# A change to a kernel

A Trainium2 kernel in Tile. Each change is traced through the code before it is run; then its result is given, and at the end why.

## The inputs

From the reference program:

~~~python
D_MODEL = 2048
BATCH = 1
SEQ = 256
DEPTH = 1
N_HEADS = 16
QK_NOPE_DIM = 128
ROPE_DIM = 64
V_HEAD_DIM = 128
Q_LORA_RANK = 512
KV_LORA_RANK = 512
MLA_WIDTH = N_HEADS * V_HEAD_DIM
CONV_WIDTH = D_MODEL
CONV_K = 3
ROPE_THETA = 10000.0
RMS_EPS = 1e-6
BLOCK_Q = 128
IN_SPLIT = [
    Q_LORA_RANK,
    KV_LORA_RANK,
    ROPE_DIM,
    MLA_WIDTH,
    CONV_WIDTH,
    CONV_WIDTH,
    CONV_WIDTH,
    CONV_WIDTH,
    D_MODEL,
    D_MODEL,
]
IN_TOTAL = sum(IN_SPLIT)
CHUNK = 64
N_META = 16
Q_BLOCK = 128
N_BRANCH = 2
BRANCH_WIDTH = D_MODEL // 2
HD_A = 128
H_A = BRANCH_WIDTH // HD_A
KV_A = H_A // 2
ROT_A = HD_A // 4
H_IDX = D_MODEL // 128
D_IDX = 64
ROT_IDX = D_IDX // 4
TOPK_MAX = 256
DK_B = 128
H_B = BRANCH_WIDTH // DK_B
DV_B = BRANCH_WIDTH // H_B
ROPE_THETA_2 = 500000.0
EPS = 1e-6
N_IN = sum(SPLIT_SIZES)
_drawn_inputs = setup_inputs
def setup_inputs(seed=0):
    out = dict(first_inputs(seed))
    for name, value in second_inputs(seed + 1).items():
        if name != "x":
            out[name + "_2"] = value
    return out
def setup_inputs(seed=0):
    import zlib
    import numpy as np
    out = dict(_drawn_inputs(seed))
    spreads = {}
    factors = {'q_a_norm_g': 8.0,
     'kv_a_norm_g': 8.0,
     'post_norm_g': 3.682,
     'hgrn_lb_logits_2': 8.0,
     'norm_g_2': 5.945,
     'q_norm_g_2': 8.0,
     'k_norm_g_2': 8.0,
     'idx_k_norm_g_2': 8.0,
     'hgrn_out_norm_g_2': 8.0}
    for name, (base, spread) in spreads.items():
        noise = np.random.default_rng([zlib.crc32(name.encode()), seed]).standard_normal(out[name].shape)
        drawn = base * np.exp(spread * noise) if base else spread * noise
        out[name] = __import__('jax').numpy.asarray(drawn.astype(out[name].dtype))
    for name, factor in factors.items():
        out[name] = (out[name] * factor).astype(out[name].dtype)
    return out
~~~

## The kernel

This version passes the check below. Parts that the changes do not touch are left out, as marked.

~~~python
from contextlib import ExitStack
import numpy as np
import concourse.bass as bass
import concourse.tile as tile
from concourse import mybir
import concourse._compat as _compat
def _warn_once_fixed(msg, *args, **kwargs):
    kwargs.pop("level", None)
    pass
_compat.warn_once_per_call_stack = _warn_once_fixed
_compat.log.warn_once_per_call_stack = _warn_once_fixed
try:
    import concourse.bass as _b
# ... lines 14 to 21 left out
OP = mybir.AluOpType
PSUM = bass.MemoryType.PSUM
EPS = 1e-6
T = 256
NM = 16
TK = T + NM
# ... lines 28 to 34 left out
def _plan():
    A = np.arange
    seq = []
    def full(key, w, c0):
        seq.append((key, w, 0, 2048, A(c0, c0 + 128)))
    def quarters(key, w, cols):
        for q in range(4):
            seq.append(((key, q), w, 512 * q, 512, cols))
    quarters("q_a", "w_in", A(512))
    for t in range(4):
        full(("c_kv", t), "w_in", 512 + 128 * t)
    seq.append(("k_rope", "w_in", 0, 2048, np.concatenate([1024 + _ROPE] * 2)))
    def conv(f):
        full(("c_in", f), "w_in", 3136 + 128 * f)
        full(("c_gate", f), "w_in", 7232 + 128 * f)
    def attn(g):
        heads = range(4 * g, 4 * g + 4)
        a = [(("kn", g), "w_kv_b", np.concatenate([A(h * 256, h * 256 + 128) for h in heads])),
             (("qn", g), "w_q_b", np.concatenate([A(h * 192, h * 192 + 128) for h in heads]))]
        if g % 2 == 0:
            a.append((("qr", g // 2), "w_q_b",
                      np.concatenate([h * 192 + 128 + _ROPE for h in range(4 * g, 4 * g + 8)])))
        a.append((("v", g), "w_kv_b", np.concatenate([A(h * 256 + 128, h * 256 + 256) for h in heads])))
        return [(k, w, 0, 512, c) for k, w, c in a]
    for f in range(2):
        conv(f)
    f = 2
    for g in range(4):
        for j, b in enumerate(attn(g)):
            seq.append(b)
            if j % 2 == 1 and f < 16:
                conv(f)
                f += 1
        conv(f)
        f += 1
    while f < 16:
        conv(f)
        f += 1
    for f in range(16):
        full(("b_gate", f), "w_in", 5184 + 128 * f)
        full(("z_conv", f), "w_in", 9280 + 128 * f)
    for f in range(16):
        full(("g_conv", f), "w_in", 13376 + 128 * f)
        full(("o_conv", f), "w_o_conv", 128 * f)
    for h in range(16):
        full(("z_mla", h), "w_in", 1088 + 128 * h)
    for f in range(16):
        full(("g_mla", f), "w_in", 11328 + 128 * f)
        full(("o_mla", f), "w_o_mla", 128 * f)
    for f in range(16):
        full(("out1", f), "w_out", 128 * f)
    kiw = np.concatenate([A(4096, 4176), A(4096, 4144)])
    quarters("kiq", "w_in_2", np.concatenate([kiw, A(3072, 3072 + 384)]))
    for t in range(3, 8):
        full(("q_i", t), "w_in_2", 3072 + 128 * t)
    for h in range(4):
        full(("k_a", h), "w_in_2", 1024 + 128 * h)
    for h in range(8):
        full(("q2", h), "w_in_2", 128 * h)
    for h in range(4):
        full(("v_a", h), "w_in_2", 1536 + 128 * h)
    def head(h):
        full(("f_b", h), "w_in_2", 5200 + 128 * h)
        full(("q_b", h), "w_in_2", 4176 + 128 * h)
        full(("i_b", h), "w_in_2", 6224 + 128 * h)
        full(("z_b", h), "w_in_2", 7248 + 128 * h)
    for h in range(6):
        head(h)
    for h in range(8):
        full(("z_a", h), "w_in_2", 2048 + 128 * h)
    for n in range(2):
        for j in range(8):
            for u in range(2):
                full(("gate", n, 2 * j + u), "w_in_2", 8272 + 2048 * n + 128 * (2 * j + u))
            seq.append((("branch", n, j), "w_branch_2", 1024 * n, 1024, A(256 * j, 256 * j + 256)))
            if n == 0 and j < 2:
                head(6 + j)
    for f in range(16):
        full(("out2", f), "w_out_2", 128 * f)
    return seq
PLAN = _plan()
NCH = len(PLAN)
_VEC = {}
_n = 0
for _k, _w in (("pre_g", 16), ("post_g", 16), ("g2", 16), ("cw0", 16), ("cw1", 16), ("cw2", 16), ("qa_g", 4),
               ("kva_g", 4), ("lb0", 8), ("lb1", 8), ("qn_g", 1), ("kn_g", 1), ("hg", 1), ("ik_g", 1), ("qn_gs", 1), ("kn_gs", 1), ("ik_gs", 1)):
    _VEC[_k] = slice(_n, _n + _w)
# ... lines 122 to 125 left out
for _k, _w in (("ident", 128), ("ones", 128), ("mask", 384), ("inv", 1), ("sign", 1)):
    _CST[_k] = slice(_n, _n + _w)
    _n += _w
NCST = _n
def _constants():
# ... lines 131 to 138 left out
    tabs = np.zeros((4, 128, TK), np.float32)
    pos = np.arange(TK).astype(np.float32)
    for i, (rd, size) in enumerate(((32, 128), (16, 64))):
        inv = (500000.0 ** (-np.arange(0, rd, 2) / rd)).astype(np.float32)
        ang = inv[:, None] * pos[None]
        cs = np.ones((size, TK), np.float32)
        sn = np.zeros((size, TK), np.float32)
# ... lines 146 to 151 left out
    for j in range(7):
        B = 1 << j
        t = np.array([b * 2 * B + B + o for b in range(64 // B) for o in range(B)])
        m = (s[:, None] // (2 * B) == t[None] // (2 * B)) & (s[:, None] % (2 * B) < B)
        lev[:, j] = np.tile(m, (1, 2))
# ... lines 157 to 162 stand in the diff
        self.done = {}
        self.credit = 0.0
        self.now = 0
    def add(self, cost, fn, *args, after=()):
        self.q.append((cost, fn, args, after))
    def mark(self, key):
        self.done[key] = self.now
    def pop(self, late=True):
        for n, (cost, fn, args, after) in enumerate(self.q[:8]):
            if all(k in self.done and (late or self.done[k] < self.now) for k in after):
                self.q.pop(n)
                self.credit -= cost
                fn(*args)
                self.mark((fn.__name__,) + args[:2])
                return True
        return False
    def run(self, budget):
        self.credit = min(self.credit + budget, budget)
        while self.credit > 0 and self.q and self.pop(False):
            pass
    def need(self, key):
        while key not in self.done:
            assert self.q and self.pop(), key
def body(ctx, tc, a):
    nc = tc.nc
# ... lines 188 to 197 stand in the diff
        return fpool.tile([128, cols], F32, name="w", tag="w", bufs=5)
    def col(n, rows=128):
        return fpool.tile([rows, n], F32, name="c", tag="c", bufs=12)
    def acc_bank():
        return ppool.tile([128, 512], F32, name="mm", tag="mm", bufs=4)
    def side_bank():
        return ppool.tile([128, 512], F32, name="sd", tag="sd", bufs=4)
    vec = const.tile([128, NVEC], F32, name="vec")
    A.dma_start(vec, a["vec"])
    cst = const.tile([128, NCST], F32, name="cst")
    eps = const.tile([128, 1], F32, name="eps")
    V.memset(eps, EPS)
    def vc(key, j=0, rows=128):
        return vec[:rows, _VEC[key].start + j:_VEC[key].start + j + 1]
# ... lines 212 to 218 stand in the diff
        return wpool.tile([128, 2048], dt, name="raw", tag="raw", bufs=RAW)
    def w_dma(i):
        raw[i] = raw_tile()
        nc.sync.dma_start(raw[i], a["wts"][i])
    def pump():
        while loads and state["live"] + loads[0][0] <= RAW:
# ... lines 225 to 234 stand in the diff
            lo[i] = wpool.tile([128, 2048], F32R, name="lo", tag="lo", bufs=3)
        s = slice(p * 2048 // n, (p + 1) * 2048 // n)
        V.tensor_sub(lo[i][:, s], raw[i][:, s], hi[i][:, s].bitcast(F32))
        if p == n - 1:
            del raw[i]
            state["live"] -= 1
# ... lines 241 to 252 stand in the diff
        def put(self, src, sl=slice(None), scale=None):
            if scale is None:
                A.activation(self.h[:, sl], src, AF.Copy)
                V.tensor_sub(self.l[:, sl], src, self.h[:, sl].bitcast(F32))
            else:
                A.activation(self.h[:, sl], src, AF.Copy, scale=scale)
                V.scalar_tensor_tensor(self.l[:, sl], src, scale, self.h[:, sl].bitcast(F32),
                                       op0=OP.mult, op1=OP.subtract)
            return self
    def mm3(ps, i, ws, x, xs, first, last):
        wh, wl = hi[i][:, ws], lo[i][:, ws]
        PE.matmul(ps, wh, x.h[:, xs], start=first, stop=False)
        PE.matmul(ps, wh, x.l[:, xs], start=False, stop=False)
        PE.matmul(ps, wl, x.h[:, xs], start=False, stop=last)
    def mm_full(i, xs_list, sl=slice(0, T), half=None):
        ps = acc_bank()[:, :sl.stop - sl.start]
        nk = len(xs_list)
        for k in range(nk):
            if k == nk // 2 and half is not None:
                half()
            mm3(ps, i, slice(128 * k, 128 * k + 128), xs_list[k], sl, k == 0, k == nk - 1)
        return ps
    def mm_cols(i, xs_list, o, ncol):
        ps = acc_bank()[:, :T]
        nk = len(xs_list)
        for k in range(nk):
            mm3(ps, i, slice(ncol * k + 128 * o, ncol * k + 128 * o + 128), xs_list[k], slice(0, T),
                k == 0, k == nk - 1)
        return ps
    def rsqrt(out, v, y, u):
        A.activation(y, v, AF.Sqrt)
        V.reciprocal(y, y)
        V.tensor_mul(u, v, y)
        V.tensor_mul(u, u, y)
        V.tensor_scalar(u, u, -0.5, 1.5, op0=OP.mult, op1=OP.add)
        V.tensor_mul(out, y, u)
    side = _Side()
    H1, XR = [], []
    xin = {}
    rr = {}
    def x_dma(k):
        xin[k] = fine()
        nc.sync.dma_start(xin[k], a["xT"][:, 256 * k:256 * k + 256])
    def x_split(k):
        H1.append(Split().put(xin[k], scale=vc("pre_g", k)))
    def x_square(k):
        A.activation(xin[k], xin[k], AF.Square)
        if k:
            G.tensor_tensor(xin[0], xin[0], xin[k], op=OP.add)
    def w_dma_part(i, p, n):
        if p == 0:
            raw[i] = raw_tile()
        s = slice(p * 2048 // n, (p + 1) * 2048 // n)
        nc.sync.dma_start(raw[i][:, s], a["wts"][i, :, s])
    for k in range(4):
        loads += [(0, x_dma, (k,)), (1 if k == 0 else 0, w_dma_part, (0, k, 4))]
    for p in range(2):
        loads += [(0, x_dma, (4 + 2 * p,)), (0, x_dma, (5 + 2 * p,)), (1 - p, w_dma_part, (1, p, 2))]
    for q in (2, 3):
        loads += [(0, x_dma, (4 * q + j,)) for j in range(4)] + [(1, w_dma, (q,))]
    loads += [(1, w_dma, (i,)) for i in range(4, NCH)]
    pump()
# ... lines 315 to 321 stand in the diff
        A.activation(hi[0][:, s], raw[0][:, s], AF.Copy)
        lo_part(0, k, 4)
    for k in range(4, 8):
# ... lines 325 to 331 stand in the diff
        xin.clear()
        v = fine()
        V.tensor_scalar(v, ps, 1.0 / 2048, EPS, op0=OP.mult, op1=OP.add)
        rr["r1"], rr["r1sq"] = fine(), fine()
        rsqrt(rr["r1"], v, fine(), fine())
        A.activation(rr["r1sq"], rr["r1"], AF.Square)
    def rope_tables():
# ... lines 339 to 341 left out
        V.tensor_scalar(ang, ang, inv, None, op0=OP.mult)
        n = fine()
        big = 1.5 * 2.0 ** 23
        V.tensor_scalar(n, ang, 1.0 / (2 * np.pi), None, op0=OP.mult)
        V.tensor_scalar(n, n, big, None, op0=OP.add)
        V.tensor_scalar(n, n, big, None, op0=OP.subtract)
# ... lines 348 to 350 left out
        for c in (c1, c2, c3):
            V.scalar_tensor_tensor(ang, n, -c, ang, op0=OP.mult, op1=OP.add)
# ... lines 353 to 356 left out
        V.tensor_scalar(rr["sin"], rr["sin"], cst[:, _CST["sign"]], None, op0=OP.mult)
        ab = fine()
        A.activation(ab, ang, AF.Abs)
        V.tensor_scalar(ab, ab, -1.0, float(np.pi / 2), op0=OP.mult, op1=OP.add)
        A.activation(rr["cos"], ab, AF.Sin)
    QA, KV = [], []
    stat = {}
    def lora_evac(ps, gain, t, out, key):
        s = Split().put(ps, scale=vc(gain, t))
        out.append(s)
        sq = fine()
        A.activation(sq, ps, AF.Square)
        if t == 0:
            stat[key] = sq
        else:
            G.tensor_tensor(stat[key], stat[key], sq, op=OP.add)
    def lora_sum(key):
        ps = side_bank()[:, :T]
        PE.matmul(ps, ones, stat[key], start=True, stop=True)
        stat[key] = ps
        t = fine()
        V.scalar_tensor_tensor(t, stat[key], 1.0 / 512, rr["r1sq"], op0=OP.mult, op1=OP.mult)
        V.tensor_scalar(t, t, EPS, None, op0=OP.add)
        rsqrt(t, t, fine(), fine())
        rr[key] = fine()
        V.tensor_mul(rr[key], t, rr["r1"])
        del stat[key]
    def q_tables():
        rr["cq"], rr["sq"] = fine(), fine()
        V.tensor_mul(rr["cq"], rr["cos"], rr["qa"])
        V.tensor_mul(rr["sq"], rr["sin"], rr["qa"])
    def kv_col():
        ps = side_bank()[:, :2]
        for t in range(2):
            PE.matmul(ps[:, t:t + 1], rr["kv"][:, 128 * t:128 * t + 128], ident[:, 0:1], start=True, stop=True)
# ... lines 392 to 394 left out
    def rotate(ps, half, c, s, out, n=T, g=None, gs=None, rows=slice(0, 128)):
        t = fine(n)
        V.stream_shuffle(t[rows], ps, _swap(half))
        if g is None:
            V.tensor_mul(t[rows], t[rows], s)
            V.tensor_mul(out, ps, c)
        else:
            V.scalar_tensor_tensor(t[rows], t[rows], gs, s, op0=OP.mult, op1=OP.mult)
            V.scalar_tensor_tensor(out, ps, g, c, op0=OP.mult, op1=OP.mult)
        V.tensor_add(out, out, t[rows])
# ... lines 405 to 411 left out
    def attn_s1(h):
        ps = side_bank()[:, :384]
        e, half = h // 2, slice(64 * (h % 2), 64 * (h % 2) + 64)
        for t, sl, n in ((0, slice(0, 128), 128), (1, slice(128, 384), 256)):
# ... lines 416 to 419 left out
        for t, sl in ((0, slice(0, 128)), (1, slice(128, 384))):
            V.tensor_tensor_reduce(out=p[:, sl], in0=ps[:, sl], in1=mask[:, sl], scale=1.0, scalar=-3e38, op0=OP.add,
                                   op1=OP.max, accum_out=m[:, t:t + 1])
        V.tensor_scalar(m, m, -MLA_SCALE, None, op0=OP.mult)
        for t, sl in ((0, slice(0, 128)), (1, slice(128, 384))):
            A.activation(p[:, sl], p[:, sl], AF.Exp, bias=m[:, t:t + 1], scale=MLA_SCALE, accum_out=sm[:, t:t + 1])
        V.reciprocal(sm, sm)
        for t, sl in ((0, slice(0, 128)), (1, slice(128, 384))):
            V.tensor_scalar(p[:, sl], p[:, sl], sm[:, t:t + 1], None, op0=OP.mult)
# ... lines 429 to 432 left out
    def attn_s2(h):
# ... lines 434 to 437 left out
        A.activation(PT[h], ps, AF.Copy)
        del SM[h]
    def attn_s3(h):
        ps = side_bank()[:, :T]
        c = slice(128 * (h % 2), 128 * (h % 2) + 128)
# ... lines 443 to 446 left out
        A.activation(ATT[h], ps, AF.Copy)
# ... lines 448 to 450 left out
    for n in range(20):
        if 0 <= n - 3 < 16:
            side.add(0.3, attn_s3, n - 3, after=[("attn_s2", n - 3)])
        if 0 <= n - 1 < 16:
            side.add(0.3, attn_s2, n - 1, after=[("attn_s1", n - 1)])
        if n < 16:
            side.add(1.4, attn_s1, n, after=[("v", n // 4), ("kv_col",), ("krope_scale",)])
    U = {}
    tmp = {}
    def c_in(f, ps):
        t = fine()
        A.activation(t, ps, AF.Copy)
        V.tensor_mul(t, t, rr["r1sq"])
        tmp["ci"] = t
    def c_gate(f, ps):
        u = fine(T + 2)
        V.memset(u[:, 0:2], 0.0)
        V.tensor_mul(u[:, 2:], ps, tmp.pop("ci"))
        U[f] = fine()
        V.tensor_scalar(U[f], u[:, 2:], vc("cw2", f), None, op0=OP.mult)
        V.scalar_tensor_tensor(U[f], u[:, 1:T + 1], vc("cw1", f), U[f], op0=OP.mult, op1=OP.add)
        V.scalar_tensor_tensor(U[f], u[:, 0:T], vc("cw0", f), U[f], op0=OP.mult, op1=OP.add)
    def silu(ps, r, n=T):
# ... lines 474 to 480 stand in the diff
        z = fine()
        V.tensor_mul(z, ps, r)
        A.activation(z, z, AF.Sigmoid)
        return z
    YC, YA, ACC, MG, OG, XT = [], [], {}, [], [], []
    def b_gate(f, ps):
        V.tensor_mul(U[f], ps, U[f])
        V.tensor_mul(U[f], U[f], rr["r1"])
    def z_conv(f, ps):
        z = silu(ps, rr["r1"])
        V.tensor_mul(z, z, U.pop(f))
        YC.append(Split().put(z))
    def g_conv(f, ps):
        tmp["g"] = gate(ps, rr["r1"])
    def o_conv(f, ps):
        ACC[f] = fine()
        V.tensor_mul(ACC[f], ps, tmp.pop("g"))
    def z_mla(h, ps):
        z = silu(ps, rr["r1"])
        V.tensor_mul(z, z, ATT.pop(h))
        YA.append(Split().put(z))
    def o_mla(f, ps):
        g = tmp.pop("g")
        V.tensor_mul(g, ps, g)
        V.tensor_add(g, g, ACC.pop(f))
        MG.append(Split().put(g))
    def out1(f, ps, s):
        sq = fine()
        A.activation(sq, ps, AF.Square)
        og = fine()
        if f < 15:
            A.activation(og, ps, AF.Copy, scale=vc("post_g", f))
        else:
            V.tensor_scalar(og, ps, vc("post_g", f), None, op0=OP.mult)
        OG.append(og)
        if f == 0:
            tmp["ss"] = sq
        elif f < 15:
            G.tensor_tensor(tmp["ss"], tmp["ss"], sq, op=OP.add)
        else:
            PE.matmul(s, ones, sq, start=False, stop=True)
            rr["v"], rr["s"] = fine(), fine()
            A.activation(rr["s"], s, AF.Sqrt, scale=1.0 / 2048, bias=eps)
            V.tensor_scalar(rr["v"], s, EPS / 2048, EPS * EPS, op0=OP.mult, op1=OP.add)
    def out1_sum():
        s = side_bank()[:, :T]
        PE.matmul(s, ones, tmp.pop("ss"), start=True, stop=False)
        return s
    def x_reload(f):
        t = fine()
# ... lines 531 to 536 stand in the diff
        meta["T"] = fine()
        A.dma_start(meta["T"], a["metaT"])
    def tab_load():
        for i in range(4):
            t = fine(TK)
            A.dma_start(t, a["tabs"][i])
            tabs.append(t)
    def meta_stats():
        sq, v = fine(), col(NM)
        A.activation(sq, meta["T"], AF.Square)
        V.tensor_reduce(v, sq.rearrange("p (k t) -> p t k", t=NM), axis=mybir.AxisListType.X, op=OP.add)
        meta["v"] = v
    def meta_scale():
        ps = side_bank()[:, :NM]
        PE.matmul(ps, ones, meta["v"], start=True, stop=True)
        v = col(NM)
        V.tensor_scalar(v, ps, 1.0 / 2048, EPS, op0=OP.mult, op1=OP.add)
        rr["R2"] = fine(TK)
        rsqrt(rr["R2"][:, :NM], v, col(NM), col(NM))
    def h2_meta(k):
        s = Split(TK)
        s.put(meta["T"][:, NM * k:NM * k + NM], slice(0, NM), scale=vc("g2", k))
# ... lines 559 to 574 stand in the diff
            if k:
                G.tensor_tensor(XT[0], XT[0], XT[k], op=OP.add)
    def r2_scale():
        ps = side_bank()[:, :T]
        PE.matmul(ps, ones, XT[0], start=True, stop=True)
        XT.clear()
        R2 = rr["R2"]
        t = fine()
        V.scalar_tensor_tensor(t, ps, 1.0 / 2048, rr.pop("v"), op0=OP.mult, op1=OP.add)
        A.activation(t, t, AF.Sqrt)
        V.reciprocal(R2[:, NM:], t)
        rr["R2sq"] = fine(TK)
        V.tensor_mul(rr["R2sq"], R2, R2)
        rr["R2x"] = R2[:, NM:]
    def r2_col():
        ps = side_bank()[:, :2]
        for t in range(2):
            PE.matmul(ps[:, t:t + 1], rr["R2x"][:, 128 * t:128 * t + 128], ident[:, 0:1], start=True, stop=True)
# ... lines 593 to 606 stand in the diff
        A.activation(ki["sq"][:64], ps[:64], AF.Square)
        A.activation(ki["w"][64:80], ps[64:80, NM:], AF.Copy)
        rotate(ps[:64], 8, tabs[2][:64], tabs[3][:64], ki["k"][:64], TK, vc("ik_g", 0, 64), vc("ik_gs", 0, 64),
               slice(0, 64))
    def ki_scale():
        ps = side_bank()[:, :TK]
        PE.matmul(ps, ones[:64], ki["sq"][:64], start=True, stop=True)
        t = fine(TK)
        V.scalar_tensor_tensor(t, ps, 1.0 / 64, rr["R2sq"], op0=OP.mult, op1=OP.mult)
        V.tensor_scalar(t, t, EPS, None, op0=OP.add)
        rsqrt(t, t, fine(TK), fine(TK))
# ... lines 618 to 620 left out
        A.activation(k[64:], k[:64], AF.Copy)
    def wi_make():
# ... lines 623 to 626 left out
        for t in range(2):
            V.tensor_scalar(w[:, 16 * t:16 * t + 16], ps[:, 16 * t:16 * t + 16], rr["R2c2"][:, t:t + 1], IDX_SCALE,
                            op0=OP.mult, op1=OP.mult)
        WI["w"] = w
    def qi_evac(t, ps):
        QI[t] = fine()
        rotate(ps, 8, tabs[2][:, NM:], tabs[3][:, NM:], QI[t])
    NK0 = NM + 128
    BOTH = ((0, slice(0, NK0), NK0), (1, slice(NK0, NK0 + TK), TK))
    sel = {}
    def idx_head(h):
        ps = side_bank()[:, :NK0 + TK]
        half = slice(64 * (h % 2), 64 * (h % 2) + 64)
        for t, sl, n in BOTH:
            PE.matmul(ps[:, sl], QI[h // 2][half, 128 * t:128 * t + 128], ki["k"][half, :n], start=True, stop=True)
        r = wide(NK0 + TK)
        A.activation(r, ps, AF.Relu)
        w = WI["w"]
        if h == 0:
            sel["s"] = wide(NK0 + TK)
        for t, sl, n in BOTH:
            wc = w[:, 16 * t + h:16 * t + h + 1]
            if h == 0:
                V.tensor_scalar(sel["s"][:, sl], r[:, sl], wc, None, op0=OP.mult)
            else:
                V.scalar_tensor_tensor(sel["s"][:, sl], r[:, sl], wc, sel["s"][:, sl], op0=OP.mult, op1=OP.add)
# ... lines 653 to 664 left out
    def sel_pen():
        s = sel["s"]
        V.tensor_scalar(s, s, -2e38, NEG, op0=OP.is_gt, op1=OP.mult)
    KA, Q2, V2, VM2, OA, fq = {}, {}, {}, {}, {}, {}
    def ka_evac(h, ps):
        KA[h], stat["k", h] = fine(TK), fine(TK)
        A.activation(stat["k", h], ps, AF.Square)
        rotate(ps, 16, tabs[0], tabs[1], KA[h], TK, vc("kn_g"), vc("kn_gs"))
    def ka_scale(h):
        sq = stat.pop(("k", h))
        ps = side_bank()[:, :TK]
        PE.matmul(ps, ones, sq, start=True, stop=True)
        V.scalar_tensor_tensor(sq, ps, 1.0 / 128, rr["R2sq"], op0=OP.mult, op1=OP.mult)
        V.tensor_scalar(sq, sq, EPS, None, op0=OP.add)
        rsqrt(sq, sq, fine(TK), fine(TK))
        V.tensor_mul(sq, sq, rr["R2"])
        V.tensor_mul(KA[h], KA[h], sq)
    def q2_evac(h, ps):
        Q2[h], fq[h] = fine(), fine()
        A.activation(fq[h], ps, AF.Square)
        rotate(ps, 16, tabs[0][:, NM:], tabs[1][:, NM:], Q2[h], T, vc("qn_g"), vc("qn_gs"))
# ... lines 686 to 693 left out
    def q2_scale():
        c = fq["c"]
        V.tensor_scalar(c, c, 1.0 / 128, EPS, op0=OP.mult, op1=OP.add)
        rsqrt(c, c, col(16), col(16))
# ... lines 698 to 766 left out
        V.tensor_tensor(m, l0, l1, op=OP.max)
# ... lines 768 to 789 left out
    def hg_init(p):
        hs = (2 * p, 2 * p + 1)
        for h in hs:
# ... lines 793 to 802 left out
            f = FB[h][:, :NM].rearrange("p (n b) -> p n b", b=2)
# ... lines 804 to 808 left out
            for j, t in enumerate((FB[h][:, :NM], TP[h][:, 256:264], TP[h][:, 264:268], TP[h][:, 268:270])):
                B = 1 << j
                kk = KS[h][:, :NM].rearrange("p (n c b) -> p n c b", c=2, b=B)[:, :, 0]
                tt = t.rearrange("p (n c) -> p n c", c=2)[:, :, 1:2].to_broadcast([128, NM // (2 * B), B])
                V.tensor_mul(kk, kk, tt)
    def totals(h, j):
        if j == 0:
            return FB[h][:, NM:]
        o = 256 - (512 >> j)
        return TP[h][:, o:o + (256 >> j)]
    def hg_diag(p):
        hs = (2 * p, 2 * p + 1)
        ps = side_bank()
        for i, h in enumerate(hs):
            for t in range(2):
                PE.matmul(ps[:, 256 * i + 128 * t:256 * i + 128 * t + 128], KS[h][:, NM + 128 * t:NM + 128 * t + 128],
                          QB[h][:, 128 * t:128 * t + 128], start=True, stop=True)
        for i, h in enumerate(hs):
# ... lines 827 to 830 left out
            V.tensor_mul(QB[h], QB[h], FB[h][:, NM:])
# ... lines 832 to 837 left out
    def hg_level(p, j):
# ... lines 839 to 841 left out
        for i, h in enumerate(hs):
            q = QB[h].rearrange("p (t n c b) -> p t n c b", t=2, c=2, b=B)
            for t in range(2):
                PE.matmul(ps[:, 128 * i + 64 * t:128 * i + 64 * t + 64], KS[h][:, NM + 128 * t:NM + 128 * t + 128],
                          q[:, t, :, 1], start=True, stop=True)
        n = 128 // B
        for i, h in enumerate(hs):
# ... lines 849 to 854 left out
            k = KS[h][:, NM:].rearrange("p (n c b) -> p n c b", c=2, b=B)[:, :, 0]
            V.tensor_mul(k, k, tt[:, :, 1:2].to_broadcast([128, n, B]))
    def hg_cross(p):
        hs = (2 * p, 2 * p + 1)
        ps = side_bank()
        for i, h in enumerate(hs):
            PE.matmul(ps[:, 128 * i:128 * i + 128], KS[h][:, NM:NM + 128], QB[h][:, 128:], start=True, stop=True)
        AX[p] = fine()
        A.activation(AX[p], ps[:, :256], AF.Copy)
        for h in hs:
            V.tensor_scalar(QB[h][:, 128:], QB[h][:, 128:], totals(h, 7)[:, 0:1], None, op0=OP.mult)
    def hg_meta(p):
        hs = (2 * p, 2 * p + 1)
        for h in hs:
            ps = side_bank()[:NM, :T]
            PE.matmul(ps, KS[h][:, :NM], QB[h], start=True, stop=True)
            AM[h] = fine(T, F32, NM)
            A.activation(AM[h], ps, AF.Copy)
            del KS[h], QB[h], FB[h], TP[h]
    def hg_out(h):
        p = h // 2
        ps = side_bank()[:, :T]
        PE.matmul(ps, VBM[p][:, 128 * (h % 2):128 * (h % 2) + 128], AM.pop(h), start=True, stop=False,
                  skip_group_check=True)
        at, v = AT.pop(h), VB.pop(h)
# ... lines 880 to 884 left out
        A.activation(OB[h], ps, AF.Copy)
        stat["o", h] = fine()
        A.activation(stat["o", h], ps, AF.Square)
        if h % 2:
            del AX[p], VBM[p]
    def ob_stat(h):
        ps = side_bank()[:, :T]
        PE.matmul(ps, ones, stat["o", h], start=True, stop=True)
        V.tensor_scalar(stat["o", h], ps, 1.0 / 128, EPS, op0=OP.mult, op1=OP.add)
# ... lines 894 to 900 stand in the diff
    def y_split(h):
        if h not in Y2B:
            side.need(("ob_norm", h))
            Y2B[h] = Split().put(YB.pop(h))
    def zb_evac(h, ps):
        ZB[h] = silu(ps, rr["R2x"])
    def za_evac(h, ps):
        z = silu(ps, rr["R2x"])
        side.need(("dsa_3", h))
        V.tensor_mul(z, z, OA.pop(h))
        Y2A[h] = Split().put(z)
    G2 = {}
    def gate2(n, f, ps):
        G2[n, f] = gate(ps, rr["R2x"])
    def branch(n, f, ps):
        g = G2.pop((n, f))
        V.tensor_mul(g, ps, g)
        if n == 0:
            ACC[f] = g
        else:
            V.tensor_add(g, g, ACC.pop(f))
            MG.append(Split().put(g))
    def out2(f, ps):
        y = OG[f]
        V.tensor_add(y, ps, y)
        eng = nc.sync if f % 2 else nc.scalar
# ... lines 927 to 938 stand in the diff
        for h in range(8):
            add(1.2, sel_round, h, after=[("sel_bound",)] + ([("sel_round", h - 1)] if h else []))
            add(0.2, q2_stat, h, after=[("q2", h), ("r2_col",)] + ([("q2_stat", 0)] if h else []))
        add(0.8, q2_scale, after=[("q2_stat", h) for h in range(8)])
        add(0.4, sel_pen, after=[("sel_round", 7)])
        for g in range(4):
            add(0.4, va_rows, g, after=[("v_a", g)] + ([("va_rows", g - 1)] if g % 2 else []))
        for n in range(11):
            if 0 <= n - 3 < 8:
                add(0.2, dsa_3, n - 3, after=[("dsa_2", n - 3), ("va_rows", (n - 3) // 2)])
            if 0 <= n - 1 < 8:
                add(0.4, dsa_2, n - 1, after=[("dsa_1", n - 1)])
            if n < 8:
                add(1.3, dsa_1, n, after=[("sel_pen",), ("q2_scale",), ("ka_scale", 3)])
        for p0 in (0, 2):
            for p in (p0, p0 + 1):
                for h in (2 * p, 2 * p + 1):
                    add(0.4, ib_rows, h, after=[("i_b", h)] + ([("ib_rows", h - 1)] if h % 2 else []))
                add(3.0, hg_init, p, after=[("q_b", 2 * p + 1)])
            last = {p: [("hg_init", p)] for p in (p0, p0 + 1)}
            steps = [(1.4, hg_diag, ())] + [(1.5, hg_level, (j,)) for j in range(7)]
            steps += [(0.4, hg_cross, ()), (0.4, hg_meta, ())]
            for c, fn, args in steps:
                for p in (p0, p0 + 1):
                    add(c, fn, p, *args, after=last[p])
                    last[p] = [(fn.__name__, p) + args]
            for h in range(2 * p0, 2 * p0 + 4):
# ... lines 966 to 975 stand in the diff
            mm3(banks[o], i, slice(512 * k + 128 * o, 512 * k + 128 * o + 128), xs_list[4 * q + k], sl,
                q == 0 and k == 0, q == 3 and k == 3)
        for j in range(16):
            if q < 3:
                one(j % 4, j // 4)
# ... lines 981 to 987 stand in the diff
        if kind == "q_a" and key[1] < 2:
# ... lines 989 to 1004 stand in the diff
            group(i, key[1], H1, [T] * 4, banks)
            if key[1] == 3:
                for t in range(4):
                    lora_evac(banks[t], "qa_g", t, QA, "qa")
        elif kind == "c_kv":
            lora_evac(mm_full(i, H1), "kva_g", key[1], KV, "kv")
        elif kind == "k_rope":
            krope_evac(mm_full(i, H1))
        elif kind in ("c_in", "c_gate", "b_gate", "z_conv", "g_conv", "z_mla", "g_mla"):
            fn = {"c_in": c_in, "c_gate": c_gate, "b_gate": b_gate, "z_conv": z_conv, "g_conv": g_conv,
                  "z_mla": z_mla, "g_mla": g_conv}[kind]
            fn(key[1], mm_full(i, H1))
        elif kind in ("kn", "qn", "qr"):
            src, r = (KV, "kv") if kind == "kn" else (QA, "qa")
            for o in range(4):
                ps = mm_cols(i, src, o, 512)
                if kind == "qr":
                    e = 4 * key[1] + o
                    QR[e] = fine()
                    rotate(ps, 16, rr["cq"], rr["sq"], QR[e])
                else:
                    dst = fine()
                    V.tensor_mul(dst, ps, rr[r])
                    (KN if kind == "kn" else QN)[4 * key[1] + o] = dst
        elif kind == "v":
            g = key[1]
            for t in range(2):
                ps = acc_bank()
                sl = slice(128 * t, 128 * t + 128)
                for k in range(4):
                    ws = slice(512 * k, 512 * k + 512)
                    PE.matmul(ps, KV[k].h[:, sl], hi[i][:, ws], start=k == 0, stop=False)
                    PE.matmul(ps, KV[k].l[:, sl], hi[i][:, ws], start=False, stop=False)
                    PE.matmul(ps, KV[k].h[:, sl], lo[i][:, ws], start=False, stop=k == 3)
                for u in range(2):
                    VV[t, 2 * g + u] = fine()
                    A.activation(VV[t, 2 * g + u], ps[:, 256 * u:256 * u + 256], AF.Copy,
                                 scale=rr["kvc"][:, t:t + 1])
        elif kind == "o_conv":
            o_conv(key[1], mm_full(i, YC))
        elif kind == "o_mla":
            o_mla(key[1], mm_full(i, YA))
        elif kind == "out1":
# ... lines 1048 to 1059 stand in the diff
                MG.clear()
                YA.clear()
                YC.clear()
                plan_second()
        elif kind in ("k_a", "v_a", "f_b", "i_b"):
            {"k_a": ka_evac, "v_a": va_evac, "f_b": fb_evac, "i_b": ib_evac}[kind](
                key[1], mm_full(i, H2, slice(0, TK)))
        elif kind in ("q_i", "q2", "q_b", "z_a", "z_b"):
            {"q_i": qi_evac, "q2": q2_evac, "q_b": qb_evac, "z_a": za_evac, "z_b": zb_evac}[kind](
                key[1], mm_full(i, H2, XS))
        elif kind == "gate":
            gate2(key[1], key[2], mm_full(i, H2, XS))
            if key[1] == 1 and key[2] < 2:
                for h in range(4 * key[2], 4 * key[2] + 4):
                    y_split(h)
        elif kind == "branch":
            n, j = key[1], key[2]
            if n == 1:
                for h in range(8):
                    y_split(h)
            Y = Y2A if n == 0 else Y2B
# ... lines 1081 to 1102 stand in the diff
        elif kind == "out1":
# ... lines 1104 to 1110 stand in the diff
            elif f == 4:
                meta_stats()
            elif f == 5:
                meta_scale()
# ... lines 1115 to 1121 stand in the diff
    ws = {"w_in": g["w_in"], "w_q_b": g["w_q_b"], "w_kv_b": g["w_kv_b"], "w_o_mla": g["w_o_mla"],
          "w_o_conv": g["w_o_conv"], "w_out": g["w_out"], "w_in_2": g["w_in_2"][0],
          "w_branch_2": g["w_branch_2"][0].reshape(2048, 2048), "w_out_2": g["w_out_2"][0]}
    wts = np.empty((NCH, 128, 2048), np.float32)
    for n, (_, w, r0, K, cols) in enumerate(PLAN):
# ... lines 1127 to 1142 left out
    return {"wts": wts,
            "xT": C(x.T.reshape(16, 128, T).transpose(1, 0, 2).reshape(128, 16 * T)),
            "metaT": C(meta.T.reshape(16, 128, NM).transpose(1, 0, 2).reshape(128, 16 * NM)),
# ... lines 1146 to 1148 left out
def kernel(**inputs):
# ... lines 1150 to 1154 left out
    for k in _ARRAYS:
        v = arrays[k]
        feed[f"in_{k}_dram"] = v
        aps[k] = nc.dram_tensor(f"in_{k}_dram", v.shape, mybir.dt.from_np(v.dtype), kind="ExternalInput").ap()
    aps["out"] = nc.dram_tensor("out_0_dram", (128, 16 * T), F32, kind="ExternalOutput").ap()
    with tile.TileContext(nc) as tc:
        with ExitStack() as ctx:
            body(ctx, tc, aps)
# ... lines 1163 to 1165 left out
~~~

## The check

Each version is built for the chip and then run in the instruction-level simulator with its race detector on. The run must end, and the outputs must be finite and agree with the reference within bounds. A version can fail by a data race, a semaphore race, a deadlock, NaN or inf, wrong values, a read of memory that it has not written, or a refusal by the build. The simulator fills memory that was never written with NaN and refuses most reads of bytes that still belong to an earlier tile. Tile gives a tile its slot at its first write; tiles of one tag take their slots in the order in which the code first writes them, while other ready work may be reordered; a deadlock over slots is found when the kernel is built.

## Change 1, to the kernel above

~~~diff
--- before.py
+++ after.py
@@ -157,6 +157,9 @@
     return c, tabs, lev.reshape(128, 7 * 128)
 def _swap(half):
     return [(i + half) % (2 * half) if i < 2 * half else i for i in range(32)]
+COST = {"c_in": 0.4, "c_gate": 1.8, "kn": 1.4, "qn": 1.4, "qr": 7.0, "v": 0.0, "b_gate": 0.8, "z_conv": 1.6, "k_a": 1.8,
+        "q_i": 1.6, "q2": 1.8, "v_a": 0.4, "i_b": 0.4, "f_b": 0.7, "q_b": 0.8, "z_b": 0.8, "z_a": 1.6, "gate": 0.4,
+        "branch": 1.4, "out1": 0.0}
 class _Side:
     def __init__(self):
         self.q = []
@@ -188,10 +191,11 @@
     PE, V, A, G = nc.tensor, nc.vector, nc.scalar, nc.gpsimd
     const = ctx.enter_context(tc.tile_pool(name="const", bufs=1))
     wpool = ctx.enter_context(tc.tile_pool(name="weights", bufs=1))
+    dpool = ctx.enter_context(tc.tile_pool(name="dram", bufs=1, space=bass.MemoryType.DRAM))
     fpool = ctx.enter_context(tc.tile_pool(name="fine", bufs=1))
     ppool = ctx.enter_context(tc.tile_pool(name="psum", bufs=1, space=PSUM))
     ctx.enter_context(tc.manual_schedule())
-    NFINE = 111
+    NFINE = 100
     def fine(cols=T, dt=F32, rows=128):
         return fpool.tile([rows, cols], dt, name="f", tag="f", bufs=NFINE)
     def wide(cols):
@@ -212,7 +216,7 @@
     ident = cst[:, _CST["ident"]]
     ones = cst[:, _CST["ones"]]
     raw, hi, lo = {}, {}, {}
-    RAW = 3
+    RAW = 4
     state = {"live": 0}
     loads = []
     def raw_tile(dt=F32):
@@ -225,10 +229,9 @@
             n, fn, args = loads.pop(0)
             state["live"] += n
             fn(*args)
-    lo_left = []
     def w_hi(i):
         if i < NCH:
-            hi[i] = wpool.tile([128, 2048], F32R, name="hi", tag="hi", bufs=3)
+            hi[i] = wpool.tile([128, 2048], F32R, name="hi", tag="hi", bufs=4)
             A.activation(hi[i], raw[i], AF.Copy)
     def lo_part(i, p, n):
         if p == 0:
@@ -241,12 +244,7 @@
             pump()
     def w_lo(i):
         if i < NCH:
-            for p in range(2):
-                lo_left.append((i, p, 2))
-    def fill(n=1):
-        while n and lo_left:
-            lo_part(*lo_left.pop(0))
-            n -= 1
+            lo_part(i, 0, 1)
     class Split:
         def __init__(self, cols=T):
             self.h, self.l = fine(cols, F32R), fine(cols, F32R)
@@ -315,7 +313,7 @@
     pos_i = fine(T, I32)
     G.dma_start(cst, a["cst"])
     G.dma_start(pos_i, a["pos"].to_broadcast([128, T]))
-    hi[0] = wpool.tile([128, 2048], F32R, name="hi", tag="hi", bufs=3)
+    hi[0] = wpool.tile([128, 2048], F32R, name="hi", tag="hi", bufs=4)
     for k in range(4):
         x_split(k)
         s = slice(512 * k, 512 * k + 512)
@@ -325,7 +323,7 @@
         x_split(k)
     w_hi(1)
     w_lo(1)
-    fill(2)
+    w_hi(2)
     def row_stats():
         ps = side_bank()[:, :T]
         PE.matmul(ps, ones, xin[0], start=True, stop=True)
@@ -474,7 +472,6 @@
         z, s = fine(n), fine(n)
         V.tensor_mul(z, ps, r)
         A.activation(s, z, AF.Sigmoid)
-        fill()
         V.tensor_mul(z, z, s)
         return z
     def gate(ps, r):
@@ -531,6 +528,7 @@
         A.dma_start(t, a["xT"][:, 256 * f:256 * f + 256])
         XT.append(t)
     H2 = []
+    XS = slice(NM, TK)
     meta = {}
     tabs = []
     def meta_load():
@@ -559,16 +557,21 @@
         H2.append(s)
     def h2_scaled(q):
         for k in range(4 * q, 4 * q + 4):
-            if q == 0:
+            G.tensor_tensor(XT[k], XT[k], rr["s"], op=OP.mult)
+    def h2_put(ks, scale=False):
+        def low(k):
+            V.scalar_tensor_tensor(H2[k].l[:, XS], OG[k], vc("g2", k), H2[k].h[:, XS].bitcast(F32),
+                                   op0=OP.mult, op1=OP.subtract)
+        last = None
+        for k in ks:
+            if scale:
                 V.tensor_mul(XT[k], XT[k], rr["s"])
-            else:
-                G.tensor_tensor(XT[k], XT[k], rr["s"], op=OP.mult)
-            if q == 0:
-                h2_put(k)
-    def h2_put(k):
-        y = OG[k]
-        V.tensor_add(y, XT[k], y)
-        H2[k].put(y, slice(NM, TK), scale=vc("g2", k))
+            V.tensor_add(OG[k], XT[k], OG[k])
+            A.activation(H2[k].h[:, XS], OG[k], AF.Copy, scale=vc("g2", k))
+            if last is not None:
+                low(last)
+            last = k
+        low(last)
     def h2_square(q):
         for k in range(4 * q, 4 * q + 4):
             A.activation(XT[k], OG[k], AF.Square)
@@ -593,14 +596,19 @@
         rr["R2c"], rr["R2c2"] = col(2), col(2)
         V.tensor_copy(rr["R2c"], ps)
         V.tensor_mul(rr["R2c2"], rr["R2c"], rr["R2c"])
-    X1 = []
+    x1_dram = dpool.tile([128, 16 * T], F32, name="x1")
     def x1_inv():
         t = rr.pop("s")
         V.reciprocal(t, t)
         rr["sinv"] = t
     def x1_make(k0):
         for k in range(k0, k0 + 4):
-            V.tensor_mul(OG[k], OG[k], rr["sinv"])
+            G.tensor_tensor(OG[k], OG[k], rr["sinv"], op=OP.mult)
+            nc.sync.dma_start(x1_dram[:, 256 * k:256 * k + 256], OG[k])
+            OG[k] = None
+    def x1_load(f):
+        OG[f] = fine()
+        A.dma_start(OG[f], x1_dram[:, 256 * f:256 * f + 256])
     ki, QI, WI = {}, {}, {}
     def kiw_evac(ps):
         ki["k"], ki["w"], ki["sq"] = fine(TK), fine(T), fine(TK)
@@ -894,7 +902,8 @@
     Y2A, Y2B, YB = {}, {}, {}
     def ob_norm(h):
         t = stat.pop(("o", h))
-        rsqrt(t, t, fine(), fine())
+        A.activation(t, t, AF.Sqrt)
+        V.reciprocal(t, t)
         V.scalar_tensor_tensor(t, OB.pop(h), vc("hg"), t, op0=OP.mult, op1=OP.mult)
         V.tensor_mul(t, t, ZB.pop(h))
         YB[h] = t
@@ -927,12 +936,15 @@
         eng.dma_start(a["out"][:, 256 * f:256 * f + 256], y)
     def plan_second():
         add = side.add
-        add(2.6, r2_scale, after=[("kiq", 3)])
-        add(3.2, ki_scale, after=[("r2_scale",)])
+        add(2.8, r2_scale, after=[("kiq", 3)])
+        add(5.5, ki_scale, after=[("r2_scale",)])
         add(0.3, r2_col, after=[("r2_scale",)])
         add(0.3, wi_make, after=[("r2_col",)])
+        add(1.7, x1_inv, after=[("r2_scale",)])
+        for k in range(0, 16, 4):
+            add(0.1, x1_make, k, after=[("x1_inv",)])
         for h in range(4):
-            add(3.4, ka_scale, h, after=[("r2_scale",), ("k_a", h)])
+            add(5.5, ka_scale, h, after=[("r2_scale",), ("k_a", h)])
         for h in range(16):
             add(0.6, idx_head, h, after=[("ki_scale",), ("wi_make",), ("q_i", 7)] + ([("idx_head", h - 1)] if h else []))
         add(0.2, sel_bound, after=[("idx_head", 15)])
@@ -966,10 +978,7 @@
                 add(0.6, hg_out, h, after=[("hg_meta", h // 2), ("ib_rows", 2 * (h // 2) + 1)])
             for h in range(2 * p0, 2 * p0 + 4):
                 add(0.3, ob_stat, h, after=[("hg_out", h)])
-                add(2.4, ob_norm, h, after=[("ob_stat", h), ("z_b", h)])
-        add(1.7, x1_inv, after=[("ob_norm", 7)])
-        for k in range(0, 16, 4):
-            add(1.4, x1_make, k, after=[("x1_inv",)])
+                add(2.8, ob_norm, h, after=[("ob_stat", h), ("z_b", h)])
     def group(i, q, xs_list, widths, banks):
         def one(o, k):
             sl = slice(0, widths[o]) if widths[o] == TK or xs_list[0].h.shape[1] == T else slice(NM, TK)
@@ -981,7 +990,6 @@
             else:
                 one(j // 4, j % 4)
     banks = None
-    XS = slice(NM, TK)
     for i, (key, _, _, _, _) in enumerate(PLAN):
         kind = key if isinstance(key, str) else key[0]
         side.now = i
@@ -989,16 +997,18 @@
             for k in range(4 * key[1] + 8, 4 * key[1] + 12):
                 x_split(k)
         if kind == "kiq":
-            if key[1] == 0:
-                h2_scaled(0)
-            if key[1] < 3:
-                h2_scaled(key[1] + 1)
-                for k in range(4 * key[1] + 4, 4 * key[1] + 8):
-                    h2_put(k)
-        w_hi(i + 2)
+            q = key[1]
+            if q == 0:
+                for k in range(12, 16):
+                    x_reload(k)
+                h2_scaled(1)
+                h2_put(range(4), True)
+            if q < 3:
+                h2_put(range(4 * q + 4, 4 * q + 8))
+            if q < 2:
+                h2_scaled(q + 2)
+        w_hi(i + 3)
         w_lo(i + 2)
-        if kind in ("q_a", "kiq"):
-            fill(2)
         if kind == "q_a":
             if key[1] == 0:
                 banks = [acc_bank()[:, :T] for _ in range(4)]
@@ -1048,12 +1058,14 @@
             s15 = []
             ps = mm_full(i, MG, half=(lambda: s15.append(out1_sum())) if key[1] == 15 else None)
             out1(key[1], ps, s15[0] if s15 else None)
-            x_reload(key[1])
+            if key[1] < 12:
+                x_reload(key[1])
         elif kind == "kiq":
             if key[1] == 0:
                 banks = [acc_bank()[:, :TK]] + [acc_bank()[:, :T] for _ in range(3)]
             group(i, key[1], H2, [TK, T, T, T], banks)
             if key[1] == 3:
+                tab_load()
                 kiw_evac(banks[0])
                 for t in range(3):
                     qi_evac(t, banks[t + 1])
@@ -1081,22 +1093,21 @@
             ys = [Y[h] for h in range(8)]
             for u in range(2):
                 branch(n, 2 * j + u, mm_cols(i, ys, u, 256))
+                if n == 1:
+                    x1_load(2 * j + u)
         elif kind == "out2":
-            if key[1] == 0:
-                side.need(("x1_make", 12))
             out2(key[1], mm_full(i, MG))
-        fill(2)
         side.mark(key if isinstance(key, tuple) else (key,))
         del hi[i], lo[i]
         if kind == "q_a":
             for k in range(4 * key[1], 4 * key[1] + 4):
                 x_square(k)
             if key[1] == 3:
-                side.q[:0] = [(0, row_stats, (), [("q_a", 3)]), (0, rope_tables, (), [("q_a", 3)]),
+                side.q[:0] = [(0, row_stats, (), [("c_kv", 0)]), (0, rope_tables, (), [("q_a", 3)]),
                               (0, lora_sum, ("qa",), [("row_stats",), ("c_kv", 1)]),
                               (0, q_tables, (), [("lora_sum", "qa"), ("rope_tables",)]),
                               (0, lora_sum, ("kv",), [("k_rope",)]),
-                              (0, kv_col, (), [("lora_sum", "kv")]),
+                              (0, kv_col, (), [("lora_sum", "kv"), ("c_in", 1)]),
                               (0, krope_scale, (), [("k_rope",), ("row_stats",)])]
         elif kind == "kiq":
             h2_square(key[1])
@@ -1104,7 +1115,6 @@
             f = key[1]
             if f == 0:
                 meta_load()
-                tab_load()
             elif f == 1:
                 lb_make()
                 lev_load()
@@ -1115,7 +1125,7 @@
             if 5 <= f < 13:
                 h2_meta(2 * f - 10)
                 h2_meta(2 * f - 9)
-        side.run(2.6)
+        side.run(2.6 - COST.get(kind, 0.5))
 _ARRAYS = ("wts", "xT", "metaT", "pos", "vec", "cst", "tabs", "lev")
 def _layout(i):
     g = {k: np.asarray(v) for k, v in i.items()}
~~~

### Trace

1. The diff, hunk by hunk.
- `COST`: a table by chunk kind, subtracted from the side budget at the end.
- `dpool`: a DRAM pool. `NFINE` 111 to 100.
- `RAW` 3 to 4; tag `hi` 3 to 4 slots; `lo` stays at 3. `lo_left` and `fill` go; `w_lo` runs one whole `lo_part`.
- Prologue: `w_hi(2)` replaces `fill(2)`. `silu` loses `fill()`.
- `XS` moves up. `h2_scaled`/`h2_put` are rewritten.
- `X1` becomes `x1_dram`; `x1_make` spills `OG`, `x1_load` fetches it.
- `ob_norm` drops the Newton step.
- `plan_second`: new costs; x1 work moves to the front.
- Main loop: `w_hi(i + 3)`, reloads of XT 12 to 15 at kiq 0, `tab_load` at kiq 3, `x1_load` in branch n=1, changed side dependencies, `side.run(2.6 - COST...)`.

2. Weight ring. Can `w_hi(i + 3)` find no raw tile? The first pump loads raw 0 to 3. The last parts of chunks 0 and 1 free two slots and load 4 and 5. At i=0, `w_hi(3)` has raw 3, and `w_lo(2)` frees raw 2 and loads 6. In a middle trip raw i+3 was loaded several trips before. `hi[i+3]` takes the slot of `hi[i-1]`, last read by the matmuls of i-1; `lo[i+2]` takes that of `lo[i-1]`. At the end `if i < NCH` guards. Closed.

3. Space. Weights 11*8192 = 90112 bytes; fine 100*1088 = 108800; wide 5*416*4 = 8320; vec about 508, cst 2568, eps 4. Sum 210312. With 12 columns of up to 128 bytes it is 211848, against about 208 KiB, the usable size the Trainium skill's SBUF page gives. The sites of some wide or constant tiles, `lev_load` among them, are left out, so the total stays open but tight.

4. First layer. `row_stats` waits for `("c_kv", 0)`, marked at i=4, and `pop(False)` wants an earlier trip, so it runs at i=5. `lora_sum("qa")` follows at 6, `q_tables` at 7, `lora_sum("kv")` at 9, `kv_col` at 12. The readers include `c_in` 0 at 9, `kn` 0 at 13, `qr` 0 at 17 and `v` 0 at 18. Each name is written first. For `qr` the budget is 2.6 - 7.0 = -4.4, but the attention steps total 32, and b_gate, z_conv, g_conv and o_conv give over 100 before `z_mla`. Closed.

5. H2. At kiq 0, XT 12 to 15 are appended, XT 4 to 7 scaled on GpSimd, H2 0 to 3 made with the scale, then 4 to 7; XT 8 to 11 are scaled. kiq 1 makes H2 8 to 11 and scales 12 to 15; kiq 2 makes 12 to 15. Each group reads only H2 4q to 4q+3. `low(last)` after the loop finishes the last low half. All operands of the GpSimd ops are in SBUF. `rr["s"]` is popped by `x1_inv` after kiq 3, when no scaling remains. Closed.

6. Spill. `x1_dram` columns 256k are written from `OG[k]` after the product with `sinv`, and read in branch n=1 into a new fine tile. DRAM is a pool tile, so the read is ordered behind the write. `OG[k] = None` is replaced before `out2`. The late `tab_load` precedes `kiw_evac`. `ob_norm` still gives a reciprocal root. Closed.

7. Fine slots in layer one. After out1 f=14: MG 32, H2 32, OG 15, XT 12 = 91, with R2 and `ss` on top. That can fit in 100.

8. Does the side queue keep pace in layer two? Budgets: q_i 1.0, k_a 0.8, q2 0.8, v_a 2.2, a head's four chunks 1.9+1.8+2.2+1.8 = 7.7, z_a 1.0. By hand: `r2_scale` at q_i 3 leaves -1.8; `ki_scale` at q_i 5 leaves -5.3; credit returns at q2 0. `ka_scale` 0 to 3 at 5.5 each run at about q2 3, v_a 0, v_a 3 and i_b 0. `idx_head` 0 then starts near q_b 1. Each later `idx_head` needs its predecessor from an earlier trip, and eight of them fill the window `self.q[:8]`, so one runs per trip: 15 more trips reach f_b of head 5. `sel_round` 0 and 1 end head 5.

9. At z_a 0, `side.need(("dsa_3", 0))` forces the remaining rounds and `va_rows`, `sel_pen` and three `dsa_1`: over 10, credit below -10. z_a 1 to 5 each force 1.9 against 1.0 and z_a 6 and 7 less, leaving about -14 to -17. Gates and branch of one j give 2.2+2.2+1.2 = 5.6. j=0, head 6 and j=1 give 18.9. So `hg_init` starts near head 7, when all eight heads are held raw. In the old code flat 2.6 budgets began this work about head 5.

10. What does that hold in tag `f`? During branch n=0: H2 16 splits = 32, read by every gate; Y2A 8 splits = 16, read until j=7; R2 1. Heads 4 to 7 raw: FB, QB, the i_b tile and ZB, 16. Heads 0 to 3 after `hg_diag`: QB, KS, TP, VB, AT, ZB = 24, with VBM 2. That is 91. ACC adds two per j. The fourteen `hg_level` steps of this group cost 21, nearly four j at 5.6, so they span roughly j=3 to j=6.

11. At j=5: 91 + ACC 12 = 103 already. At the diag step around j=2 FB still lives, 4 more: 95 + ACC 4 + G2 2 = 101. The pool has 100. None of these can be released first: AT and VB wait for `hg_out`, TP for `hg_cross`, ACC for n=1, H2 for later gates, and every such reader comes later in program order.

12. Does the same count contradict the passing code? There OG adds 16, but heads 0 to 3 are down to four YB. With heads 4 to 7 in levels near j=4: 32+16+1+16+10+4+24+2 = 105, with AX and tables about 111, which fits in 111. The count agrees with the old constant. The spill frees 16, the pool shrinks by 11, and the lag holds four more heads. The evac helpers for f_b, q_b and i_b and parts of `hg_init` are left out, so the per-head figure rests on the names used elsewhere.

13. Branch n=1, end of j=6: MG 28, ACC 2, OG 14, H2 32, Y2B 16, R2 1, G2 2 = 95. That fits.

14. Weighing. The weight ring, H2 order, spill and dependencies close. The likeliest fault is the fine tag running past 100 live tiles during branch n=0, where a first write waits for a slot whose release depends on later instructions; the build would find that as a deadlock. Second is the tight SBUF total. The forecast is a slot deadlock, with doubt left by the hidden allocation lines.

Verdict before the run: it deadlocks (chance of passing: 42 in 100).

### Result

The version deadlocked.

~~~text
DeadlockException: Deadlock detected!
Tile f_17634 (needed by I-17635, InstTensorTensor from kernel.py::479) is waiting for a slot of tag 'f' (without tag= or offset=, a tile's tag is its name) of pool 'fine' (bufs=100); all of that tag's slots are held by f_11223, f_11232, f_11233, f_11236, f_11237, f_11302, f_11303, f_11306, f_11307, f_11372, f_11373, f_11376, f_11377, f_11442, f_11443, f_11446, f_11447, f_11512, f_11513, f_11516, f_11517, f_11582, f_11583, f_11586, f_11587, f_11652, f_11653, f_11656, f_11657, f_11720, f_11721, f_11724, f_11725, f_13788, f_13919, f_14046, f_14177, f_14310, f_14441, f_14574, f_14710, f_14781, f_1 [cut]
Tile raw_17652 (needed by I-17653, InstDMACopy from kernel.py::226) is waiting for a slot of tag 'raw' (without tag= or offset=, a tile's tag is its name) of pool 'weights' (bufs=4); all of that tag's slots are held by raw_17365, raw_17434, raw_17503, raw_17583.
If the tiles on a line above must be live at the same time, raise bufs= for their tag or give some of them another tag.
  line 1170, in kernel: with tile.TileContext(nc) as tc:
~~~

## Why change 1 failed

Another version passed the same check. Against the failing version (the hunks that bear on the fault; 7 others are left out):

~~~diff
--- before.py
+++ after.py
@@ -195,13 +203,13 @@
     fpool = ctx.enter_context(tc.tile_pool(name="fine", bufs=1))
     ppool = ctx.enter_context(tc.tile_pool(name="psum", bufs=1, space=PSUM))
     ctx.enter_context(tc.manual_schedule())
-    NFINE = 100
+    NFINE = 104
     def fine(cols=T, dt=F32, rows=128):
         return fpool.tile([rows, cols], dt, name="f", tag="f", bufs=NFINE)
     def wide(cols):
         return fpool.tile([128, cols], F32, name="w", tag="w", bufs=5)
     def col(n, rows=128):
-        return fpool.tile([rows, n], F32, name="c", tag="c", bufs=12)
+        return fpool.tile([rows, n], F32, name="c", tag="c", bufs=8)
     def acc_bank():
         return ppool.tile([128, 512], F32, name="mm", tag="mm", bufs=4)
     def side_bank():
@@ -216,7 +224,7 @@
     ident = cst[:, _CST["ident"]]
     ones = cst[:, _CST["ones"]]
     raw, hi, lo = {}, {}, {}
-    RAW = 4
+    RAW = 3
     state = {"live": 0}
     loads = []
     def raw_tile(dt=F32):
~~~

The message says `all of that tag's slots are held` for tag `f` (`bufs=100`). The waiting I-17635 is an `InstTensorTensor`, by line position likely `V.tensor_mul(z, ps, r)` in `gate`. The printed holders open with one single tile and eight groups of four. These are likely `R2` and the 32 `H2` halves, which every later gate still reads. The next holders, about 130 ids apart, are likely tiles of early recurrence heads; the list is then cut.

The change spills `OG` (16 tiles) but cuts `NFINE` by 11. It also lets `side.run(2.6 - COST.get(kind, 0.5))` delay the side work, so heads 0 to 3 are unfinished when heads 6 and 7 arrive. `ACC` grows by two per `j`: 91 tiles plus `ACC` and two `G2` passes 100. The new tile needs a slot whose release lies behind later instructions. The raw line likely follows from the stall.

The rule is the one stated under The check, a slot is given at first write, in code order per tag, together with `tc.manual_schedule()`, which here keeps each engine's instructions in the order written, so the waiting write holds up the later ones on its engine. The message adds that every slot of the tag was held.

`NFINE = 104` adds four slots to the tag that ran out, and `RAW = 3` gives back 8192 bytes per partition against the 4352 added. Of the printed lines, only this one acts on the shortage, and it does so by capacity. Seven hunks are left out, so the diff does not show whether the four slots suffice alone.

On a chip. The build stops while the instructions are being ordered, so no program exists and nothing reaches a chip.

The trace in hindsight. The forecast was right. Step 11 decided it, resting on the lag in steps 8 and 9 and the 91 tiles of step 10; the sum of step 10 recounts correctly. Step 12 is weak: its sum is 105, and "about 111" adds `AX` and tables, so agreement with the old constant is a guess. So is step 9's "about head 5" for the old code. Step 10 rests on left-out evac lines. Step 11's count taken to the gates of `j=6`, 103 plus two `G2`, would also pass the 104 slots of the version that passed, so either that count is somewhat high or a left-out hunk lowers the peak. The result settles that the tag runs out; the exact `j` stays open because the list is cut. On the items of step 3 the passing version totals 207496 bytes against 211848, so it has more room.

To carry over. When a change lowers a tag's `bufs` and also delays the work that retires its tiles, recount the live tiles at the new peak, with every partly finished item included, rather than subtracting only what the change frees.
